# A change to a kernel

A Trainium2 kernel in raw Bass. Each change is traced through the code before it is run; then its result is given, and at the end why.

## The inputs

From the reference program:

~~~python
D_MODEL = 1024
BATCH = 1
SEQ = 256
DEPTH = 1
HEAD_DIM = 64
MIX_WIDTH = D_MODEL
A_WIDTH = D_MODEL // 4
A_HEADS = A_WIDTH // HEAD_DIM
A_DK = HEAD_DIM
A_DV = HEAD_DIM
B_WIDTH = D_MODEL // 2
B_BLOCKS = B_WIDTH // HEAD_DIM
B_CONV = 4
LRU_C = 8.0
C_WIDTH = MIX_WIDTH - A_WIDTH - B_WIDTH
C_HEADS = C_WIDTH // HEAD_DIM
C_DV = HEAD_DIM
C_DK = C_DV // 2
C_GATE_RANK = 16
C_GATE_NORM = 16.0
CHUNK = 64
D_FF = 2688
FFN_CONV = 3
EPS = 1e-6
F_FLOOR = 1e-20
IN_SIZES = (A_HEADS * A_DK, A_HEADS * A_DK, A_HEADS * A_DV, A_HEADS * A_DV,
            B_WIDTH, B_WIDTH,
            C_HEADS * C_DK, C_HEADS * C_DK, C_WIDTH, C_WIDTH, C_GATE_RANK)
IN_SPLITS = tuple(int(s) for s in np.cumsum(IN_SIZES)[:-1])
IN_COLS = int(sum(IN_SIZES))
DEPTH_2 = 2
BLK = 128
GRID_W = 64
WIN_HEADS = 4
WIN_KV_HEADS = 2
WINDOW = 128
MLA_HEADS = 4
MLA_Q_RANK = 256
MLA_KV_RANK = 128
MLA_NOPE = 64
MLA_ROPE = 32
MLA_V = 64
AX_HEADS = 4
AX_KV_HEADS = 2
DIFF_HEADS = 4
DIFF_QK = 32
def setup_inputs(seed=0):
    out = dict(first_inputs(seed))
    for name, value in second_inputs(seed + 1).items():
        if name != "x":
            out[name + "_2"] = value
    return out
def setup_inputs(seed=0):
    import zlib
    import numpy as np
    out = dict(_drawn_inputs(seed))
    spreads = {}
    factors = {'hgrn_norm': 3.765,
     'rg_b_a': 8.0,
     'rg_b_x': 4.866,
     'gla_b_gate': 4.128,
     'gla_norm': 3.719,
     'win_sink_2': 8.0,
     'mla_q_norm_2': 8.0,
     'mla_kv_norm_2': 8.0,
     'ax_q_norm_2': 8.0,
     'ax_k_norm_2': 8.0,
     'diff_subln_2': 8.0}
    for name, (base, spread) in spreads.items():
        noise = np.random.default_rng([zlib.crc32(name.encode()), seed]).standard_normal(out[name].shape)
        drawn = base * np.exp(spread * noise) if base else spread * noise
        out[name] = jnp.asarray(drawn.astype(out[name].dtype))
    for name, factor in factors.items():
        out[name] = (out[name] * factor).astype(out[name].dtype)
    return out
~~~

## The kernel

This version passes the check below. Parts that the changes do not touch are left out, as marked.

~~~python
from contextlib import ExitStack
import numpy as np
import concourse.bass as bass
from concourse import mybir
from concourse.alu_op_type import AluOpType as ALU
F32 = mybir.dt.float32
BF16 = mybir.dt.bfloat16
I32 = mybir.dt.int32
F32R = mybir.dt.float32r
ACT = mybir.ActivationFunctionType
X = mybir.AxisListType.X
P = 128
S = 256
M = S // P
D = 1024
KD = D // P
HALF = 512
# ... lines 18 to 35 left out
WIN_Q, WIN_K, WIN_V = 0, 256, 384
MLA_Q, MLA_KV, MLA_KR = 512, 768, 896
AX_Q, AX_K, AX_V = 928, 1184, 1312
DF_Q, DF_K, DF_V = 1440, 1696, 1952
NOPE, ROPE = 64, 32
DFF2 = 2816
FT2 = DFF2 // P
# ... lines 43 to 53 stand in the diff
FFN_FIRST = [sum(FFN_TILES[:f]) for f in range(len(FFN_TILES))]
TAIL = 4
RING = 4
DOWN_LAG = (2, 1)
T_ORDER = [A_Q, A_F, C_Q, B_X, B_X + 256, B_G, B_G + 256]
TOK_ORDER = [A_I, A_G, C_V, C_G]
CHUNKS = ([("t", 0, j) for j in range(len(T_ORDER))] + [("tok", 0, j) for j in range(len(TOK_ORDER))]
          + [("out", 0, j) for j in range(4)] + [("ffn", 0, j) for j in range(FT1)])
for _l in range(LAYERS):
    CHUNKS += [("ffn", 1 + 2 * _l, j) for j in range(FT2)]
    CHUNKS += [("in2", _l, j) for j in range(len(IN2_CHUNKS))] + [("out2", _l, j) for j in range(4)]
    CHUNKS += [("ffn", 2 + 2 * _l, j) for j in range(FT2)]
CHUNK_NO = {c: i for i, c in enumerate(CHUNKS)}
# ... lines 67 to 69 left out
PAR_AT = {name: sum(n for _, n in PARS[:i]) for i, (name, _) in enumerate(PARS)}
N_PAR = sum(n for _, n in PARS)
GAINS = [("ax_q_norm_2", 64), ("ax_k_norm_2", 64), ("diff_subln_2", 64), ("win_sink_2", 4), ("lam", 128), ("init", 2)]
KINDS = ["win", "ax", "dif", "mla"]
SLOTS = [(kind, m, pr) for kind in KINDS for m in range(M) for pr in range(4 if kind == "dif" else 2)]
UNITS = [(kind, m, pr) for kind in KINDS for m in range(M) for pr in range(2)]
SLOTS_OF = [[v for v in range(len(SLOTS)) if SLOTS[v][:2] == (kind, m) and (SLOTS[v][2] // 2 if kind == "dif" else SLOTS[v][2]) == pr]
# ... lines 77 to 87 left out
OUT_PAIRS = {"out": ((2, 4), (0, 6)), "out2": ((0, 4), (2, 6))}
PROB_RING = 4
# ... lines 90 to 122 left out
        self.sem, self.n, self.at, self.counted = sem, 0, {}, False
    def one(self, event=None, by=1):
        self.n += by
        self.at[event] = self.n
        return by
# ... lines 128 to 134 left out
def program(nc, A, C, out):
    ctx = ExitStack()
    with ctx:
        def sb(name, shape, dt=F32):
            return ctx.enter_context(nc.sbuf_tensor(name, shape, dt))
        bank = [ctx.enter_context(nc.psum_tensor(f"bank{i}", [P, HALF], F32)) for i in range(8)]
# ... lines 141 to 154 left out
        wt_high, wt_low_v, wt_low_p = signal("weights_high"), signal("weights_low_vector"), signal("weights_low_pool")
        dn_high, dn_low = signal("down_high"), signal("down_low")
        t_done, tok_done = signal("feature_product_done"), signal("token_product_done")
# ... lines 158 to 163 left out
        x_added, var_done, dev_done, scale_done = (signal(n) for n in ("x_added", "variance_done", "deviation_done", "scale_done"))
        normed_a, normed_v = signal("normed_scalar"), signal("normed_vector")
        h_turned = signal("h_transposed")
        h_high, h_low = signal("h_high"), signal("h_low")
# ... lines 168 to 195 left out
        st_gu = [sb(f"st_gu{i}", [P, KD * WCOLS]) for i in range(2)]
        hi_gu = [sb(f"hi_gu{i}", [P, KD * WCOLS], F32R) for i in range(2)]
        lo_gu = [sb(f"lo_gu{i}", [P, KD * WCOLS], F32R) for i in range(2)]
        st_dn = [sb(f"st_dn{i}", [P, D]) for i in range(2)]
        x = sb("x", [P, M, D])
        n = sb("n", [P, M, D])
        xT = sb("xT", [P, KD, 2, S], F32R)
        xTh, xTl = xT[:, :, 0, :], xT[:, :, 1, :]
        at_down = -(-nc.sbuf_base // 32) * 32
        hi_out3 = sb("hi_out3", [P, KD * WCOLS], F32R)
        lo_out3 = sb("lo_out3", [P, KD * WCOLS], F32R)
        at_proj = -(-nc.sbuf_base // 32) * 32
        proj = sb("proj", [P, M, IN2])
        def over(name, width, offset):
            return nc.alloc_sbuf_tensor_at(name, [P, width], F32R, offset=offset)
        hi_out2, lo_out2 = over("hi_out2", KD * WCOLS, at_proj), over("lo_out2", KD * WCOLS, at_proj + 4 * KD * WCOLS)
        hi_dn = [over(f"hi_dn{i}", D, (at_down, at_proj)[i // 2] + 4 * D * (i % 2)) for i in range(RING)]
        lo_dn = [over(f"lo_dn{i}", D, (at_down, at_proj)[i // 2] + 4 * (KD * WCOLS + D * (i % 2))) for i in range(RING)]
# ... lines 214 to 219 left out
        zeros = sb("zeros", [P, HALF], BF16)
# ... lines 221 to 224 left out
        gb = sb("gb", [P, 2, D])
# ... lines 226 to 231 left out
        gbo = sb("gbo", [P, M, D])
# ... lines 233 to 256 left out
        def all_partitions(ap1d, width):
            return ap1d.rearrange("(a n) -> a n", a=1).to_broadcast([P, width])
        c = Carve()
        o_tok = n
        ig = proj[:, :, 0:D]
# ... lines 262 to 265 left out
        ks = c(2, 3, S)
        zf = ks[:, 0, 0:2, :]
# ... lines 268 to 272 left out
        sil = n[:, :, HALF:D]
        spl, lb, oml, lbt = c(4), c(2), c(2), c(2)
        lr, wup = c(S), c(P)
        xpv = proj[:, :, D:D + 2 * (S + 4)].rearrange("p m (b s) -> p m b s", b=2)
# ... lines 277 to 280 left out
        wab = [t_[:, :, :].rearrange("p a b -> p (a b)").rearrange("p (b j) -> p b j", b=4) for t_ in (nonlin, act32)]
# ... lines 282 to 306 left out
        gains = c2(sum(width for _, width in GAINS))
        hq = c2(M, 16)
        hr = hq[:, :, 8:16]
        SCALE_A, SCALE_B, SCALE_C, SCALE_D = HD ** -0.5, (NOPE + ROPE) ** -0.5, HD ** -0.5, 32 ** -0.5
        gv, at = {}, 0
        for name, width in GAINS:
            gv[name] = gains[:, at:at + width]
            at += width
        lr_st, lr_hi, lr_lo = (t_[:, 0:KD * LR_RANK] for t_ in (st_dn[0], hi_dn[0], lo_dn[0]))
        wuq3 = st_dn[0][:, 0:768].rearrange("p (k n) -> p k n", k=2)
        wukv2 = st_dn[1][:, 0:HALF]
# ... lines 318 to 321 left out
        v_of = {"win": (proj, PWIN_V), "mla": (n, 768), "ax": (proj, PAX_V), "dif": (proj, PDF_V)}
        om = [gbo[:, m, :] for m in range(M)]
        def slot_smalls(v):
            return [small[:, 4 + PROB_RING * w + v % PROB_RING, 0:2] for w in range(4)]
        def pair_smalls(v):
            at = v % PROB_RING
            return [small[:, 4 + PROB_RING * w + at:4 + PROB_RING * w + at + 2, 0:2] for w in range(4)]
        def prob_bank(u):
            return bank[7 if UNITS[u][0] == "mla" else 3]
# ... lines 331 to 341 stand in the diff
        low_by_pool = {CHUNK_NO["t", 0, 0]} | {CHUNK_NO["out2", l, 1] for l in range(LAYERS)}
        def outside_ring(c):
            kind, _, j = CHUNKS[c]
            return kind in ("out", "out2") and j >= 2 or kind == "in2" and j == 2
        def third_place(c):
            return CHUNKS[c][0] != "in2" and CHUNKS[c][2] == 2
        def high_of(c):
# ... lines 349 to 366 stand in the diff
            if heads is None:
                return [tuple(split_view(t_, c) for t_ in tensors)]
            staged = tensors[0][:, :].rearrange("p (k a b d) -> p b k a d", k=KD, a=heads, b=2)
            kept = [t_[:, :].rearrange("p (k b a d) -> p b k a d", k=KD, a=heads, b=2) for t_ in tensors[1:]]
            return [(staged[:, b], *(t_[:, b] for t_ in kept)) for b in range(2)]
# ... lines 372 to 378 stand in the diff
                return IN2_CHUNKS[j]
            return [({"t": T_ORDER, "tok": TOK_ORDER}[kind][j], width_of(c))]
        def half_source(c, i):
            kind, st, j = CHUNKS[c]
            w = A["w_out"][0] if kind == "out" else A["w_out_2"][st]
            b0 = OUT_PAIRS[kind][j // 2][i]
            return w[b0 * P:(b0 + 2) * P, (j % 2) * HALF:(j % 2 + 1) * HALF].rearrange("(k p) n -> p k n", p=P)
        def pair_source(c, w):
            _, f, j = CHUNKS[c]
# ... lines 388 to 401 left out
        def wait_low(eng, c):
            s = wt_low_p if c in low_by_pool else wt_low_v
            eng.wait_ge(s.sem, s[c])
# ... lines 405 to 415 left out
        def wait_used(eng, c):
            kind, st, j = CHUNKS[c]
            if kind == "ffn":
                eng.wait_ge(up_done.sem, up_done[tile_no(st, j)])
            elif kind == "t" or kind == "in2" and j in FEATURES2:
                eng.wait_ge(t_done.sem, t_done[c, 1 if width_of(c) == WCOLS else 0])
            else:
                eng.wait_ge(tok_done.sem, tok_done[c, 0 if kind == "out2" and j == 0 else 1])
        def hT_quad(t_, m, q):
            return t_[:, 4 * q:4 * q + 4, m * P:(m + 1) * P]
        NORMS = [(1.0, EPS1, False, None), (1.0, EPS1, False, ("out", 0)), (1.0, EPS1, False, ("ffn", 0))]
        for l in range(LAYERS):
            for st in (("ffn", 1 + 2 * l), ("out2", l), ("ffn", 2 + 2 * l)):
# ... lines 429 to 438 left out
        def wait_summed(eng, i, m, h):
# ... lines 440 to 442 left out
            else:
                eng.wait_ge(tok_done.sem, tok_done[CHUNK_NO[kind, st, 2 + h], m])
        def sync_program(sp):
            def load_cols(c):
# ... lines 447 to 449 left out
                if CHUNKS[c][0] in ("out", "out2"):
                    for i in range(2):
                        sp.dma_start(cols_view(st_gu[c % 2], c)[:, 2 * i:2 * i + 2, :], half_source(c, i)).then_inc(ld.sem, ld.dma(c if i else None))
                    return
                for c0, width in pieces_of(c):
                    sp.dma_start(cols_view(st_gu[c % 2], c)[:, :, at:at + width], cols_source(c, c0, width)).then_inc(
                        ld.sem, ld.dma(c if at + width == width_of(c) else None))
                    at += width
# ... lines 458 to 474 left out
            def norm_rows(i):
                sp.wait_ge(normed_v.sem, normed_v[i - 1, 1, 1])
                if i == 2:
                    sp.dma_start(gb[:, 0, :], all_partitions(A["norm_final"], D)).then_inc(norm_rows_loaded.sem, norm_rows_loaded.dma(i))
                else:
                    for w, name in enumerate(("ln_g_2", "ln_b_2")):
                        sp.dma_start(gb[:, w, :], all_partitions(A[name][(i - 3) // 3, (i - 3) % 3], D)).then_inc(
# ... lines 482 to 538 left out
            sp.dma_start(gb[:, 0, :], all_partitions(A["norm_ffn"][0], D)).then_inc(norm_rows_loaded.sem, norm_rows_loaded.dma(1))
            ffn_first_loads(0)
            sp.wait_ge(h_low.sem, h_low[1, 1, 1])
            ffn_loads(0)
            for l in range(LAYERS):
                ffn_first_loads(1 + 2 * l)
                ffn_loads(1 + 2 * l)
                for j in range(len(IN2_CHUNKS)):
# ... lines 547 to 551 left out
                for j in range(2):
                    load_cols(CHUNK_NO["out2", l, j])
                norm_rows(4 + 3 * l)
                for j in range(2, 4):
                    load_cols(CHUNK_NO["out2", l, j])
                ffn_first_loads(2 + 2 * l)
                if l + 1 < LAYERS:
                    sp.wait_ge(h_low.sem, h_low[("mix", l), 1, 1])
                    layer_vectors(l + 1)
                ffn_loads(2 + 2 * l)
            for m in range(M):
                for h in range(2):
                    sp.wait_ge(normed_v.sem, normed_v[LAST, m, h])
                    sp.dma_start(out[0, m * P:(m + 1) * P, h * HALF:(h + 1) * HALF], x[:, m, h * HALF:(h + 1) * HALF]).then_inc(
                        stored.sem, stored.dma((m, h)))
            sp.wait_ge(stored.sem, stored[1, 1])
        def pool_program(pool):
            def weights_low(c):
                pool.wait_ge(wt_high.sem, wt_high[c])
                for staged, high, low in split_views([st_gu[c % 2], high_of(c), low_of(c)], c):
# ... lines 572 to 579 left out
            def k_factors(lev):
# ... lines 581 to 588 left out
                pool.tensor_tensor(ks[:, z], gk, e3, ALU.mult).then_inc(k_decayed.sem, k_decayed.one(lev))
# ... lines 590 to 594 left out
            def axial_gains(l, m):
                axh = proj[:, m, PAX_Q:PAX_Q + 384].rearrange("p (h d) -> p h d", d=HD)
# ... lines 597 to 616 left out
            def axial_rotation(l, m):
                rp = rope[:, m, :].rearrange("p (a b) -> p a b", a=6)
                axh = proj[:, m, PAX_Q:PAX_Q + 384].rearrange("p (h d) -> p h d", d=HD)
# ... lines 620 to 623 left out
            def key_rotation(l, m):
# ... lines 625 to 628 left out
                pool.tensor_copy(mkk[:, m, :, 64:96], bc(proj[:, m, PKR:PKR + 32], 1, 4)).then_inc(own_p.sem, own_p.one())
# ... lines 630 to 647 left out
        def tensor_program(pe):
# ... lines 649 to 659 left out
            def fill(b, count):
                for _ in range(count):
                    pe.matmul(bank[b][:, :], zeros[:, 0:P], zeros[:, :], start=True, stop=True, skip_group_check=True)
            def wait_h(event, m, k):
                if k % 4 == 0:
                    pe.wait_ge(h_low.sem, h_low[event, m, k // 4])
# ... lines 666 to 676 left out
            def t_block(c, z, b, first=False):
                hv, lv = (t_[c % 2][:, :].rearrange("p (k n) -> p k n", k=KD)[:, :, z * P:(z + 1) * P] for t_ in (hi_gu, lo_gu))
                if first:
                    pe.wait_ge(wt_high.sem, wt_high[c])
                    for k in range(KD):
                        if k % 2 == 0:
                            pe.wait_ge(h_high.sem, h_high[0, k // 2])
                        pe.matmul(bank[b][:, 0:S], hv[:, k, :], xTh[:, k, :], start=k == 0, stop=False)
                    for k in range(KD):
                        if k % 2 == 0:
                            pe.wait_ge(h_low.sem, h_low[0, k // 2])
                        pe.matmul(bank[b][:, 0:S], hv[:, k, :], xTl[:, k, :], start=False, stop=False)
                    wait_low(pe, c)
                    for k in range(KD):
                        i = pe.matmul(bank[b][:, 0:S], lv[:, k, :], xTh[:, k, :], start=False, stop=k == KD - 1)
                else:
                    wait_low(pe, c)
                    for k in range(KD):
                        i = mm3(bank[b][:, 0:S], (hv[:, k, :], lv[:, k, :]), (xTh[:, k, :], xTl[:, k, :]), k == 0, k == KD - 1)
                i.then_inc(t_done.sem, t_done.one((c, z)))
            def token_half(c, m, o, event=None):
                hv, lv = cols_view(high_of(c), c), cols_view(low_of(c), c)
                ms_ = slice(m * P, (m + 1) * P)
                wait_low(pe, c)
                for k in range(KD):
                    if event is not None:
                        wait_h(event, m, k)
                    i = mm3(o, (xTh[:, k, ms_], xTl[:, k, ms_]), (hv[:, k, :], lv[:, k, :]), k == 0, k == KD - 1)
                i.then_inc(tok_done.sem, tok_done.one((c, m)))
            def token_chunk(c, out_of):
                for m in range(M):
                    token_half(c, m, out_of(m))
            def gate_up(f, j, event=None):
                g, c = tile_no(f, j), CHUNK_NO["ffn", f, j]
                gate, up = bank[4 + g % 2], bank[6 + g % 2]
                hv, lv = pair_view(high_of(c), c), pair_view(low_of(c), c)
                wait_low(pe, c)
                for w, b, done in ((0, gate, gate_done), (1, up, up_done)):
                    for k in range(KD):
# ... lines 716 to 718 left out
                        pe.matmul(b[:, :], hv[:, w, k, :], xT[:, k, :, :].rearrange("p a b -> p (a b)"), start=k == 0, stop=k == KD - 1,
                                  skip_group_check=True)
                    for k in range(KD):
                        i = pe.matmul(b[:, 0:S], lv[:, w, k, :], xTh[:, k, :], start=False, stop=k == KD - 1, skip_group_check=True)
# ... lines 723 to 729 left out
            def gate_up_tokens(f, j, m, event=None, turned=None):
                g, c = tile_no(f, j), CHUNK_NO["ffn", f, j]
                o = bank[(4, 6)[m] + g % 2][:, 0:S].rearrange("p (w n) -> p w n", w=2)
                hv, lv = pair_view(high_of(c), c), pair_view(low_of(c), c)
                ts = slice(m * P, (m + 1) * P)
                wait_low(pe, c)
                for k in range(KD):
# ... lines 737 to 740 left out
                    i = mm3(o, (xTh[:, k, ts], xTl[:, k, ts]), (hv[:, :, k, :], lv[:, :, k, :]), k == 0, k == KD - 1)
                done = tok_gate_up if m == 0 else up_done
                i.then_inc(done.sem, done.one(g))
            def down(f, j, m):
# ... lines 745 to 749 left out
                for h in range(2):
                    hs, ts = slice(h * HALF, (h + 1) * HALF), slice(m * P, (m + 1) * P)
                    i = mm3(bank[2 * m + h][:, :], (actTh[:, t, ts], actTl[:, t, ts]), (hi_dn[t][:, hs], lo_dn[t][:, hs]),
# ... lines 753 to 757 left out
            def ffn(f, i, src):
                tail = range(FFN_TILES[f] - TAIL, FFN_TILES[f])
                turn(src, i, 0)
                idle = 6 + tile_no(f, 0) % 2
                fill(idle, 4)
                if f == 0:
                    fill(idle, 6)
                    turn(src, i, 1)
                    fill(idle, 5)
                else:
                    gate_up_tokens(f, 0, 0, i)
                    gate_up_tokens(f, 1, 0)
                    fill(idle, 1)
                    turn(src, i, 1)
                    fill(idle, 4)
# ... lines 773 to 790 left out
            fill(2, 5)
# ... lines 792 to 806 left out
            for k in range(KD):
                ks_ = slice(k * LR_RANK, (k + 1) * LR_RANK)
                i = mm3(bank[6][0:LR_RANK, 0:S], (lr_hi[:, ks_], lr_lo[:, ks_]), (xTh[:, k, :], xTl[:, k, :]), k == 0, k == KD - 1)
# ... lines 810 to 814 left out
            def chunk(j):
# ... lines 816 to 824 left out
                else:
# ... lines 826 to 831 left out
                    token_chunk(c, lambda m: bank[6 + m][:, 0:WCOLS])
            def slot_of(b, r, pr):
                return (2 * pr + b, r * P) if b < 2 else (2 + b, pr * P)
            def scores(lev, pr, kt, qt, narrow=(False, True)):
                qq, kk = (gq, gk) if lev == 0 else (qs[:, lev % 2], ks[:, lev % 2])
                for b, r in ((0, 0), (1, 0), (0, 1), (1, 1), (0, 2), (2, 0), (1, 2), (3, 0)):
# ... lines 838 to 840 left out
                    bk, c0 = slot_of(b, r, pr)
                    i = pe.matmul(bank[bk][:, c0:c0 + P], kk[base:base + rws, blk, kt * P:(kt + 1) * P],
# ... lines 843 to 845 left out
            def outputs(m, part, vt):
                if part == 1:
                    pe.matmul(bank[6 + m][:, :], zeros[:, 0:P], zeros[:, :], start=True, stop=False, skip_group_check=True)
                for b in range(4):
                    for r, (head, _, _, _) in enumerate(BANK_HEADS[b]):
                        v0 = (head * HD) if head < 4 else 512 + (head - 4) * HD
                        i = pe.matmul(bank[6 + m][:, head * HD:(head + 1) * HD], scoreT[:, part, BANK_SLOT[b] + r, :], ig[:, vt, v0:v0 + HD],
                                      start=(part == 0), stop=(part != 1), skip_group_check=True)
                i.then_inc(o_done.sem, o_done.one((m, part)))
# ... lines 855 to 865 left out
            for lev in range(LEV_N):
# ... lines 867 to 874 left out
                else:
                    pe.wait_ge(tok_copied_a.sem, tok_copied_a[10, 1])
                    fill(7, 4)
                    pe.wait_ge(selected.sem, selected[lev - 1, 1, 0])
                    scores(lev, 0, 0, 1, (False,))
                    fill(7, 3)
# ... lines 881 to 890 left out
            def out_part(m, h, q):
                cn = CHUNK_NO["out", 0, 2 * q + h]
                hv, lv = cols_view(high_of(cn), cn), cols_view(low_of(cn), cn)
                ts = slice(m * P, (m + 1) * P)
                wait_low(pe, cn)
                for kk, k in enumerate(((2, 3, 4, 5), (0, 1, 6, 7))[q]):
                    i = mm3(bank[2 * m + h][:, :], (xTh[:, k, ts], xTl[:, k, ts]), (hv[:, kk, :], lv[:, kk, :]), q == 0 and kk == 0, q == 1 and kk == 3,
                            skip_group_check=True)
                i.then_inc(tok_done.sem, tok_done.one((cn, m)))
            fill(5, 4)
# ... lines 901 to 910 left out
            out_part(*early[3], 0)
            pe.wait_ge(mix_low.sem, mix_low[3])
            for m in range(M):
                for h in range(2):
                    out_part(m, h, 1)
# ... lines 916 to 931 stand in the diff
                    cn = CHUNK_NO["in2", l, c]
                    if c == 2:
                        pe.wait_ge(h_low.sem, h_low[i, 1, z])
                    else:
                        wait_projected(pe, l, c - 1, z)
                    if c not in FEATURES2:
                        token_half(cn, z, bank[6 + z][:, 0:width_of(cn)])
                        return
                    hv, lv = cols_view(high_of(cn), cn), cols_view(low_of(cn), cn)
                    wait_low(pe, cn)
                    for k in range(KD):
                        p = mm3(bank[6 + z][:, 0:S], (hv[:, k, z * P:(z + 1) * P], lv[:, k, z * P:(z + 1) * P]), (xTh[:, k, :], xTl[:, k, :]), k == 0, k == KD - 1)
                    p.then_inc(t_done.sem, t_done.one((cn, z)))
                def axial_turn(w):
                    if w == 0:
                        pe.wait_ge(h_low.sem, h_low[i, 0, 1])
# ... lines 948 to 950 left out
                    for b in range(2 - w):
                        for m in range(M):
                            src = proj[:, m, PAX_Q + b * P:PAX_Q + (b + 1) * P] if w == 0 else proj[:, m, PAX_K:PAX_K + P]
                            t = pe.transpose(bank[5][:, (2 * b + m) * P:(2 * b + m + 1) * P], src, ident[:, :])
# ... lines 955 to 964 left out
                def up_projection(m, w):
# ... lines 966 to 972 left out
                    ts = slice(m * P, (m + 1) * P)
                    if w == 0:
                        for b in range(2):
                            t = pe.matmul(bank[5][:, 0:384], cT[:, b, ts], wuq3[:, b, :], start=(b == 0), stop=(b == 1))
                    else:
                        t = pe.matmul(bank[5][:, :], cT[:, 2, ts], wukv2, start=True, stop=True)
                    t.then_inc(up_proj.sem, up_proj.one((l, m, w)))
                def latent_turn(w, p0):
# ... lines 981 to 985 left out
                    src = (mq, mkk)[w]
                    for z in range(2):
                        for m in range(M):
                            t = pe.transpose(bank[5][0:96, (2 * z + m) * P:(2 * z + m + 1) * P], src[:, m, p0 + z, :], ident[:, :])
                    t.then_inc(qk_turned.sem, qk_turned.one((l, "mla", w, p0)))
                def logits(v0):
                    for v in (v0, v0 + 1):
                        if BANK_BEFORE[v] is not None:
                            pe.wait_ge(exp_ok.sem, exp_ok[l, BANK_BEFORE[v]])
                        elif LOGIT_BANK[v] == 6:
# ... lines 996 to 1002 stand in the diff
                            wait_projected(pe, l, c, z)
                    if v0 == FIRST_SLOT["dif"]:
                        for c, z in ((6, 0), (6, 1), (7, 0), (7, 1)):
                            wait_projected(pe, l, c, z)
                    if v0 == FIRST_SLOT["ax"]:
# ... lines 1008 to 1010 left out
                    kind, m, _ = SLOTS[v0]
                    ts = slice(m * P, (m + 1) * P)
# ... lines 1013 to 1019 left out
                    for z in range(2):
                        for v in (v0, v0 + 1):
                            pr = SLOTS[v][2]
                            if kind == "mla":
                                q_, k_ = mlaq[0:96, 2 * pr + z, ts], mlak[0:96, 2 * pr + z, :]
                            elif kind == "dif":
                                rows_ = slice(32 * pr, 32 * pr + 32)
                                q_, k_ = difq[rows_, z, ts], difk[rows_, z, :]
                            else:
                                rows_ = slice(64 * pr, 64 * pr + 64)
                                q_, k_ = (winq, axq)[kind == "ax"][rows_, z, ts], (wink, axk)[kind == "ax"][rows_, :]
# ... lines 1031 to 1033 left out
                def probabilities(u):
                    kind, _, _ = UNITS[u]
# ... lines 1036 to 1041 left out
                    elif u == FIRST_UNIT["mla"]:
                        pe.wait_ge(h_low.sem, h_low[("mix", l), 1, 0])
                    else:
                        pe.wait_ge(prob_copied.sem, prob_copied[l, u - 1])
                    for b in range(2 * M):
                        if kind == "dif":
                            src = pb[:, SLOTS_OF[u][b // M] % PROB_RING, (b % M) * P:(b % M + 1) * P]
                        else:
                            src = pb[:, SLOTS_OF[u][0] % PROB_RING, b * P:(b + 1) * P]
                        t = pe.transpose(prob_bank(u)[:, b * P:(b + 1) * P], src, ident[:, :])
                    t.then_inc(prob_turned.sem, prob_turned.one((l, u)))
                def weighted(u):
                    kind, m, pr = UNITS[u]
                    pe.wait_ge(prob_copied.sem, prob_copied[l, u])
                    if u == 0:
                        pe.wait_ge(h_low.sem, h_low[i, 0, 0])
# ... lines 1058 to 1072 left out
                def turn_mix(m, q):
                    if q == 0:
# ... lines 1075 to 1077 left out
                        else:
                            pe.wait_ge(h_low.sem, h_low[("mix", l), 0, 0])
# ... lines 1080 to 1086 left out
                def out_part(m, h, q, blocks=range(KD // 2)):
                    cn = CHUNK_NO["out2", l, 2 * q + h]
                    hv, lv = cols_view(high_of(cn), cn), cols_view(low_of(cn), cn)
                    ts = slice(m * P, (m + 1) * P)
                    wait_low(pe, cn)
                    pe.wait_ge(h_low.sem, h_low[("mix", l), m, q])
                    for kk in blocks:
                        k = 4 * q + kk
                        p = mm3(bank[2 * m + h][:, :], (xTh[:, k, ts], xTl[:, k, ts]), (hv[:, kk, :], lv[:, kk, :]), k == 0, k == KD - 1, skip_group_check=True)
                    if blocks[-1] == KD // 2 - 1:
                        p.then_inc(tok_done.sem, tok_done.one((cn, m)))
# ... lines 1098 to 1147 left out
        def scalar_program(act):
            def weights_high(c):
# ... lines 1150 to 1153 left out
                for staged, high in split_views([st_gu[c % 2], high_of(c)], c):
                    i = act.activation(high, staged, ACT.Copy)
                i.then_inc(wt_high.sem, wt_high.one(c))
# ... lines 1157 to 1161 left out
            def turned_high(event, m, quads=(0, 1)):
                for q in quads:
                    act.wait_ge(h_turned.sem, h_turned[event, m, q])
                    act.activation(hT_quad(xTh, m, q), turn_bank(event, m, q)[:, :].rearrange("p (a b) -> p a b", a=4), ACT.Copy).then_inc(
                        h_high.sem, h_high.one((event, m, q)))
            def first_norm():
                for m in range(M):
# ... lines 1169 to 1172 left out
                    for q in ((0, 1) if m == 0 else (1,)):
                        qs_ = slice(q * HALF, (q + 1) * HALF)
# ... lines 1175 to 1180 left out
                for j in range(KD // 2):
                    act.wait_ge(h_turned.sem, h_turned[0, j])
                    for z in range(2):
                        i = act.activation(xTh[:, 2 * j + z, :], bank[4 + j][:, z * S:(z + 1) * S], ACT.Copy, scale=col("norm_mix", 2 * j + z))
                    i.then_inc(h_high.sem, h_high.one((0, j)))
            def deviation(i, m):
                for h in range(2):
                    act.wait_ge(x_added.sem, x_added[i, m, h])
                    junk, xs = (act32, nonlin)[h][:, :, :].rearrange("p a b -> p (a b)"), x[:, m, h * HALF:(h + 1) * HALF]
# ... lines 1190 to 1196 left out
                act.activation(sd[:, m:m + 1], ms[:, m:m + 1], ACT.Sqrt, scale=1.0 / D).then_inc(dev_done.sem, dev_done.one((i, m)))
# ... lines 1198 to 1221 left out
            def first_downs(f):
                if f % 2 == 0:
                    last = CHUNK_NO["out" if f == 0 else "out2", 0 if f == 0 else (f - 2) // 2, 3]
                    act.wait_ge(tok_done.sem, tok_done[last, 1])
                for j in range(2):
                    down_weights_high(tile_no(f, j))
            def ffn(f):
# ... lines 1229 to 1250 left out
                for j in range(by_tokens, tiles):
# ... lines 1252 to 1265 left out
                    follows = CHUNK_NO["ffn", f, j] + 2 < len(CHUNKS)
# ... lines 1267 to 1322 left out
            def half_chunk(j, z):
# ... lines 1324 to 1329 left out
                else:
                    act.wait_ge(tok_done.sem, tok_done[c, z])
                    act.activation(ig[:, z, (j - 4) * 256:(j - 3) * 256], bank[6 + z][:, 0:WCOLS], ACT.Copy).then_inc(
# ... lines 1333 to 1337 left out
            def lru_gates(g):
                dst, bias = ((ra, "rg_b_a"), (gi, "rg_b_x"))[g]
                for pair in range(2):
                    act.wait_ge(lru_gated.sem, lru_gated[g, pair])
                    for b in (2 * pair, 2 * pair + 1):
                        i = act.activation(dst[:, b, :], bank[6 + pair][:, (b % 2) * S:(b % 2 + 1) * S], ACT.Sigmoid, bias=col(bias, b))
                    i.then_inc(lru_gate_ok.sem, lru_gate_ok.one((g, pair)))
            def head_squares(m, part, sq):
                act.wait_ge(o_done.sem, o_done[m, part])
# ... lines 1347 to 1349 left out
                act.activation(sq[:, 0:HALF], bank[6 + m][:, :], ACT.Square).then_inc(heads_squared.sem, heads_squared.one(m))
# ... lines 1351 to 1398 left out
            act.wait_ge(tok_done.sem, tok_done[10, 1])
            act.activation(xTh[:, 2:6, :], gi, ACT.Copy).then_inc(lru_high.sem, lru_high.one(0))
# ... lines 1401 to 1407 left out
            for j, dst in enumerate((0, 1, 6, 7)):
                act.wait_ge(heads_turned.sem, heads_turned[j])
                act.activation(xTh[:, dst, :], bank[4 + j][:, 0:S], ACT.Copy, scale=head_gain(j)).then_inc(heads_high.sem, heads_high.one(j))
            weights_high(CHUNK_NO["out", 0, 3])
            act.preload_act_table(ACT.Sqrt)
            norm_behind_out(1, 0)
            first_downs(0)
            ffn(0)
# ... lines 1416 to 1422 stand in the diff
                        dst, src = copied_views(b, l, c, z)
                        p = act.activation(dst, src, ACT.Copy)
                    elif c == 5 or c == 3:
                        at = z if c == 5 else 2
                        act.activation(cT[:, at, :], b[:, 0:S], ACT.Copy, scale=lat_gain[:, at:at + 1])
                        p = act.activation(sqT[:, at, :], b[:, 0:S], ACT.Square)
                    else:
                        dst, scale = {2: (winq, SCALE_A), 6: (difq, SCALE_D), 7: (difk, 1.0)}[c]
                        p = act.activation(dst[:, z, :], b[:, 0:S], ACT.Copy, scale=scale)
                    p.then_inc(proj_a.sem, proj_a.one((l, c, z)))
                def exponentials(v):
                    kind, m, pr = SLOTS[v]
                    nm, sm, _, ex = slot_smalls(v)
# ... lines 1436 to 1442 left out
                        for z in range(2):
                            p = act.activation(ex[:, z:z + 1], nm[:, z:z + 1], ACT.Exp, bias=gv["win_sink_2"][:, 2 * pr + z:2 * pr + z + 1])
                    p.then_inc(exp_ok.sem, exp_ok.one((l, v)))
                def probabilities(u):
                    act.wait_ge(prob_turned.sem, prob_turned[l, u])
# ... lines 1448 to 1454 stand in the diff
                act.activation(hr[:, :, 2:8], hr[:, :, 2:8], ACT.Sqrt).then_inc(axial_dev.sem, axial_dev.one(l))
                weights_high(CHUNK_NO["in2", l, 4])
                project(2, 1)
                act.wait_ge(lam_sum.sem, lam_sum[l])
                act.activation(lexp, lsum, ACT.Exp).then_inc(lam_exp.sem, lam_exp.one(l))
                project(3, 1)
                weights_high(CHUNK_NO["in2", l, 5])
                exponentials(0)
                project(4, 1)
                weights_high(CHUNK_NO["in2", l, 6])
                split_after = {1: ("in2", l, 7), 3: ("in2", l, 8), 5: ("out2", l, 0), 7: ("out2", l, 1), 12: ("out2", l, 2), 13: ("out2", l, 3)}
                units = len(UNITS)
                for s in range(units):
# ... lines 1468 to 1472 left out
                    if s < len(BESIDE) and by_scalar(*BESIDE[s]):
                        project(*BESIDE[s])
# ... lines 1475 to 1505 left out
        def vector_program(dve):
            def weights_low(c):
                if c in low_by_pool:
                    return
                dve.wait_ge(wt_high.sem, wt_high[c])
                for staged, high, low in split_views([st_gu[c % 2], high_of(c), low_of(c)], c):
# ... lines 1512 to 1519 left out
            def turned_low(event, m, quads=(0, 1)):
                for q in quads:
                    dve.wait_ge(h_high.sem, h_high[event, m, q])
                    dve.tensor_tensor(hT_quad(xTl, m, q), turn_bank(event, m, q)[:, :].rearrange("p (a b) -> p a b", a=4),
                                      hT_quad(xTh, m, q).bitcast(F32), ALU.subtract).then_inc(h_low.sem, h_low.one((event, m, q)))
            def add(i, m, h):
                xs = x[:, m, h * HALF:(h + 1) * HALF]
                wait_summed(dve, i, m, h)
                dve.scalar_tensor_tensor(out=xs, in0=xs, scalar=NORMS[i][0], in1=bank[2 * m + h][:, :], op0=ALU.mult, op1=ALU.add,
                                         accum_out=row_sum[:, m, h:h + 1]).then_inc(x_added.sem, x_added.one((i, m, h)))
            def centre(i, m):
                dve.wait_ge(x_added.sem, x_added[i, m, 1])
                if NORMS[i][2]:
                    dve.tensor_scalar(minus_mean[:, m:m + 1], row_sum[:, m, 0:1], row_sum[:, m, 1:2], -1.0 / D, ALU.add, ALU.mult).then_inc(
                        mean_done.sem, mean_done.one((i, m)))
            def statistics(i, m, h):
                dve.bn_stats(stats[:, m, h, :], x[:, m, h * HALF:(h + 1) * HALF]).then_inc(own_v.sem, own_v.one())
            def variance(i, m):
                one = slice(m, m + 1)
# ... lines 1539 to 1545 left out
                else:
                    dve.wait_ge(squares_summed.sem, squares_summed[i, m])
                    k = dve.tensor_scalar(ms[:, one], square_sum[:, m, 0:1], square_sum[:, m, 1:2], NORMS[i][1] * D, ALU.add, ALU.add)
                k.then_inc(var_done.sem, var_done.one((i, m)))
            def normalize(i, m):
                one = slice(m, m + 1)
                halves = [(h, slice(h * HALF, (h + 1) * HALF)) for h in range(2)]
# ... lines 1553 to 1605 left out
            def first_norm():
                def scales(m):
                    one = slice(m, m + 1)
# ... lines 1609 to 1621 left out
                dve.tensor_scalar(n[:, 1, 0:HALF], x[:, 1, 0:HALF], rs[:, 1:2], None, ALU.mult).then_inc(normed_v.sem, normed_v.one((0, 1, 0)))
                for j in range(KD // 2):
                    dve.wait_ge(h_high.sem, h_high[0, j])
                    for z in range(2):
                        zs = slice(z * S, (z + 1) * S)
                        i = dve.scalar_tensor_tensor(out=xTl[:, 2 * j + z, :], in0=bank[4 + j][:, zs], scalar=col("norm_mix", 2 * j + z), in1=xTh[:, 2 * j + z, :].bitcast(F32),
                                                     op0=ALU.mult, op1=ALU.subtract)
                    i.then_inc(h_low.sem, h_low.one((0, j)))
# ... lines 1630 to 1632 left out
            def ffn(f):
                tiles = FFN_TILES[f]
                by_tokens = BY_TOKENS if f else 0
                def product_tokens(j, m):
                    g, ts = tile_no(f, j), slice(m * P, (m + 1) * P)
                    dve.wait_ge(nonlin_done.sem, nonlin_done[g, m])
                    dve.scalar_tensor_tensor(out=act32[:, g % 2, ts], in0=nonlin[:, g % 2, ts], scalar=0.5, in1=bank[(4, 6)[m] + g % 2][:, P:2 * P],
# ... lines 1640 to 1657 left out
                for j in range(by_tokens, tiles):
# ... lines 1659 to 1678 left out
                    follows = CHUNK_NO["ffn", f, j] + 2 < len(CHUNKS)
# ... lines 1680 to 1747 left out
            def factors(lev, src, dst, done):
# ... lines 1749 to 1751 left out
                dve.tensor_tensor(dst[:, lev % 2], src, e3, ALU.mult).then_inc(done.sem, done.one(lev))
# ... lines 1753 to 1778 left out
            def head_sums(m, sq):
                dve.wait_ge(heads_squared.sem, heads_squared[m])
                dve.tensor_reduce(hsum[:, m, :], sq[:, 0:HALF].rearrange("p (h d) -> p h d", d=HD), X, ALU.add).then_inc(own_v.sem, own_v.one())
            def gated(m):
                dve.wait_ge(gate_silu.sem, gate_silu[m])
                dve.wait_ge(heads_squared.sem, heads_squared[m])
                dve.tensor_tensor(o_tok[:, m, 0:HALF], bank[6 + m][:, :], sil[:, m, :], ALU.mult).then_inc(own_v.sem, own_v.one())
            decays(1)
            for lev in range(LEV_N - 1):
# ... lines 1788 to 1792 left out
                if lev == 0:
                    factors(1, gq, qs, q_decayed)
                    factors(1, gk, ks, k_decayed)
# ... lines 1796 to 1823 left out
            dve.tensor_tensor(xTl[:, 2:6, :], gi, xTh[:, 2:6, :].bitcast(F32), ALU.subtract).then_inc(mix_low.sem, mix_low.one("lru"))
# ... lines 1825 to 1834 left out
            for m in range(M):
                o3 = o_tok[:, m, 0:HALF].rearrange("p (h d) -> p h d", d=HD)
                dve.tensor_tensor(o3, o3, bc(hrs[:, m, :], 2, HD), ALU.mult).then_inc(heads_ok.sem, heads_ok.one(m))
            weights_low(CHUNK_NO["out", 0, 2])
            for j, dst in enumerate((0, 1, 6, 7)):
                dve.wait_ge(heads_high.sem, heads_high[j])
                dve.scalar_tensor_tensor(out=xTl[:, dst, :], in0=bank[4 + j][:, 0:S], scalar=head_gain(j), in1=xTh[:, dst, :].bitcast(F32),
                                         op0=ALU.mult, op1=ALU.subtract).then_inc(mix_low.sem, mix_low.one(j))
            weights_low(CHUNK_NO["out", 0, 3])
            norm_behind_out(1, 0)
            first_downs(0)
            ffn(0)
# ... lines 1847 to 1853 stand in the diff
                        p = dve.tensor_copy(*copied_views(b, l, c, z))
                    elif c == 3:
                        p = dve.tensor_copy(wink, b[:, 0:S])
                    else:
                        dst, scale = {2: (winq, SCALE_A), 6: (difq, SCALE_D), 7: (difk, 1.0)}[c]
                        p = dve.tensor_scalar(dst[:, z, :], b[:, 0:S], scale, None, ALU.mult)
                    p.then_inc(proj_v.sem, proj_v.one((l, c, z)))
                def axial_squares(m):
                    axh = proj[:, m, PAX_Q:PAX_Q + 384]
# ... lines 1863 to 1888 left out
                def reciprocals(u):
# ... lines 1890 to 1894 left out
                    if kind == "dif":
                        _, sm, rr, ratio = pair_smalls(first)
# ... lines 1897 to 1907 left out
                    _, sm, rr, ex = slot_smalls(first)
# ... lines 1909 to 1921 left out
                def turned_copy(event, dst, width, scale):
                    dve.wait_ge(qk_turned.sem, qk_turned[event])
                    p, b = dst.shape[0], bank[5][0:dst.shape[0], 0:width]
                    if len(dst.shape) == 3:
                        b = b.rearrange("p (a b) -> p a b", a=2)
                    dve.tensor_scalar(dst, b, scale, None, ALU.mult).then_inc(qk_copied.sem, qk_copied.one(event))
# ... lines 1928 to 1938 left out
                def subln():
# ... lines 1940 to 1942 left out
                    dve.tensor_scalar(hq[:, :, 0:4], hq[:, :, 0:4], gv["init"][:, 1:2], None, ALU.mult).then_inc(own_v.sem, own_v.one())
                    own()
                    for m in range(M):
                        d3 = om[m][:, 768:1024].rearrange("p (h d) -> p h d", d=HD)
                        dve.tensor_tensor(d3, d3, bc(hq[:, m, 0:4], 2, HD), ALU.mult).then_inc(own_v.sem, own_v.one())
                        own()
# ... lines 1949 to 1960 stand in the diff
                weights_low(CHUNK_NO["in2", l, 3])
                dve.wait_ge(axial_dev.sem, axial_dev[l])
                dve.reciprocal(hr[:, :, 2:8], hr[:, :, 2:8]).then_inc(axial_ok.sem, axial_ok.one(l))
                project(2, 0)
                weights_low(CHUNK_NO["in2", l, 4])
                lambda_and_sink()
                project(3, 0)
                maxima(0)
                weights_low(CHUNK_NO["in2", l, 5])
                project(4, 0)
                maxima(1)
                reciprocals(0)
                split_after = {0: ("in2", l, 6), 2: ("in2", l, 7), 4: ("in2", l, 8), 6: ("out2", l, 0), 12: ("out2", l, 2), 13: ("out2", l, 3)}
                units = len(UNITS)
                for s in range(units + 1):
# ... lines 1976 to 1988 left out
                    if s < len(BESIDE) and not by_scalar(*BESIDE[s]):
                        project(*BESIDE[s])
# ... lines 1991 to 2039 left out
def kernel(**inputs):
# ... lines 2041 to 2052 left out
    out = nc.dram_tensor("out", (1, S, D), F32, kind="ExternalOutput").ap()
# ... lines 2054 to 2056 left out
~~~

## The check

Each version is built for the chip and then run in the instruction-level simulator with its race detector on. The run must end, and the outputs must be finite and agree with the reference within bounds. A version can fail by a data race, a semaphore race, a deadlock, NaN or inf, wrong values, a read of memory that it has not written, or a refusal by the build. The simulator fills memory that was never written with NaN and refuses most reads of bytes that still belong to an earlier tile. The race detector takes semaphore waits and drains, with what follows from them, as order. Queue order serves between TensorE's matmuls and transposes, except in the row-tile case below; on another engine it does not order a compute instruction's write after an earlier compute instruction's read, whatever the distance. It also counts as data races, when nothing orders them, two engines on one PSUM bank and 32-partition quadrant, reads included; two matmuls from different row tiles of one tiling mode into one bank and quadrant; and two Pool instructions in which different Q7 cores both read or both write the same 16 partitions, the cores being counted from each operand's start partition. A wait on an engine's compute instruction covers its earlier compute instructions. Most reads of SBUF or PSUM bytes last written under another tensor's name are refused, padding included.

## Change 1, to the kernel above

~~~diff
--- before.py
+++ after.py
@@ -43,11 +43,13 @@
 EPS2 = 1e-5
 ALPHA = float((2 * LAYERS) ** 0.25)
 WCOLS = 256
-IN2_CHUNKS = [[(AX_Q, 256)], [(AX_K, 128), (MLA_KR, 32)], [(WIN_Q, 256)], [(WIN_K, 128), (MLA_KV, 128)],
+IN2_BY_HALF = [(MLA_KR, 96), (AX_Q + 128, 64), (AX_Q + 64, 64), (AX_Q + 192, 192)]
+IN2_CHUNKS = [IN2_BY_HALF, IN2_BY_HALF, [(WIN_Q, 256)], [(WIN_K, 128), (MLA_KV, 128)],
               [(WIN_V, 128), (AX_V, 128)], [(MLA_Q, 256)], [(DF_Q, 256)], [(DF_K, 256)], [(DF_V, 256)]]
 FEATURES2 = (2, 3, 5, 6, 7)
-TOKENS2 = {4: 0, 0: 256, 1: 512, 8: 672}
-PWIN_V, PAX_V, PAX_Q, PAX_K, PKR, PDF_V = 0, 128, 256, 512, 640, 672
+HALF_ROWS2 = (0, 1)
+TOKENS2 = {4: 0, 1: 256, 8: 672}
+PWIN_V, PAX_V, PKR, PAX_Q, PAX_K, PDF_V = 0, 128, 256, 288, 544, 672
 BESIDE = [(c, z) for c in range(5, len(IN2_CHUNKS)) for z in range(2)]
 FFN_TILES = [FT1] + [FT2] * (2 * LAYERS)
 BY_TOKENS = 2
@@ -331,11 +333,8 @@
         def by_scalar(c, z):
             return z == 1 or c == 5
         def copied_views(b, l, c, m):
-            dst, src = proj[:, m, TOKENS2[c]:TOKENS2[c] + width_of(CHUNK_NO["in2", l, c])], b[:, 0:width_of(CHUNK_NO["in2", l, c])]
-            if c == 0:
-                dst = dst.rearrange("p (b a d) -> p b a d", b=2, a=2)
-                src = src.rearrange("p (a b d) -> p b a d", a=2, b=2)
-            return dst, src
+            width = width_of(CHUNK_NO["in2", l, c])
+            return proj[:, m, TOKENS2[c]:TOKENS2[c] + width], b[:, 0:width]
         def wait_projected(eng, l, c, z):
             s = proj_a if by_scalar(c, z) else proj_v
             eng.wait_ge(s.sem, s[l, c, z])
@@ -349,18 +348,21 @@
             return (hi_out2 if third_place(c) else hi_out3) if outside_ring(c) else hi_gu[c % 2]
         def low_of(c):
             return (lo_out2 if third_place(c) else lo_out3) if outside_ring(c) else lo_gu[c % 2]
+        def by_half_rows(c):
+            kind, _, j = CHUNKS[c]
+            return kind in ("out", "out2") or kind == "in2" and j in HALF_ROWS2
         def width_of(c):
             kind, st, j = CHUNKS[c]
             if kind == "in2":
                 return sum(width for _, width in IN2_CHUNKS[j])
             return HALF if kind in ("out", "out2") else WCOLS
         def cols_view(t_, c):
-            k = KD // 2 if CHUNKS[c][0] in ("out", "out2") else KD
+            k = KD // 2 if by_half_rows(c) else KD
             return t_[:, :].rearrange("p (k n) -> p k n", k=k)[:, :, 0:width_of(c)]
         def pair_view(t_, c):
             return t_[:, :].rearrange("p (w k n) -> p w k n", w=2, k=KD)
         def split_view(t_, c):
-            return t_[:, :] if width_of(c) >= WCOLS else cols_view(t_, c)
+            return t_[:, :] if width_of(c) in (WCOLS, HALF) else cols_view(t_, c)
         def split_views(tensors, c):
             kind, _, j = CHUNKS[c]
             heads = {2: 2, 6: 4, 7: 4}.get(j) if kind == "in2" else None
@@ -372,7 +374,8 @@
         def cols_source(c, c0, width):
             kind, st, j = CHUNKS[c]
             w = {"t": A["w_in"][0], "tok": A["w_in"][0], "in2": A["w_in_2"][st]}[kind]
-            return w[:, c0:c0 + width].rearrange("(k p) n -> p k n", p=P)
+            rows_ = slice(j * (KD // 2) * P, (j + 1) * (KD // 2) * P) if by_half_rows(c) else slice(0, D)
+            return w[rows_, c0:c0 + width].rearrange("(k p) n -> p k n", p=P)
         def pieces_of(c):
             kind, st, j = CHUNKS[c]
             if kind == "in2":
@@ -916,16 +919,31 @@
             ffn(0, 1, n)
             def first_projections(l):
                 i = 3 + 3 * l
-                c = CHUNK_NO["in2", l, 0]
+                def part(j, m):
+                    c = CHUNK_NO["in2", l, j]
+                    hv, lv = cols_view(high_of(c), c), cols_view(low_of(c), c)
+                    o, ts = bank[m][:, 0:width_of(c)], slice(m * P, (m + 1) * P)
+                    ks = range(j * KD // 2, (j + 1) * KD // 2)
+                    pe.wait_ge(wt_high.sem, wt_high[c])
+                    pe.wait_ge(h_high.sem, h_high[i, m, j])
+                    for k in ks:
+                        pe.matmul(o, xTh[:, k, ts], hv[:, k - ks[0], :], start=k == 0, stop=False)
+                    pe.wait_ge(h_low.sem, h_low[i, m, j])
+                    for k in ks:
+                        pe.matmul(o, xTl[:, k, ts], hv[:, k - ks[0], :], start=False, stop=False)
+                    wait_low(pe, c)
+                    for k in ks:
+                        p = pe.matmul(o, xTh[:, k, ts], lv[:, k - ks[0], :], start=False, stop=k == KD - 1)
+                    p.then_inc(tok_done.sem, tok_done.one((c, m)))
                 turn(x, i, 0)
-                fill(7, 4)
-                token_half(c, 0, bank[0][:, 0:WCOLS], i)
-                fill(7, 3)
+                fill(7, 1)
+                for j in HALF_ROWS2:
+                    part(j, 0)
+                fill(7, 1)
                 turn(x, i, 1)
-                pe.wait_ge(x_added.sem, x_added[i, 1, 0])
-                token_half(c + 1, 0, bank[2][:, 0:width_of(c + 1)])
-                token_half(c, 1, bank[1][:, 0:WCOLS], i)
-                token_half(c + 1, 1, bank[3][:, 0:width_of(c + 1)])
+                fill(7, 1)
+                for j in HALF_ROWS2:
+                    part(j, 1)
             def mixers(l):
                 i = 3 + 3 * l
                 def half(c, z):
@@ -996,7 +1014,7 @@
                             wait_projected(pe, l, 8, 0)
                         else:
                             wait_projected(pe, l, 1, 0)
-                            wait_projected(pe, l, 0, 1)
+                            wait_projected(pe, l, 1, 1)
                     if v0 == FIRST_SLOT["win"]:
                         pe.wait_ge(slopes_ok.sem, slopes_ok["all"])
                         for c, z in ((2, 0), (2, 1), (3, 0)):
@@ -1416,7 +1434,7 @@
             norm(2)
             def mixers(l):
                 def project(c, z):
-                    cn, b = CHUNK_NO["in2", l, c], (bank[(0, 2)[c] + z] if c < 2 else bank[6 + z])
+                    cn, b = CHUNK_NO["in2", l, c], (bank[z] if c == 1 else bank[6 + z])
                     done = t_done if c in FEATURES2 else tok_done
                     act.wait_ge(done.sem, done[cn, z])
                     if c not in FEATURES2:
@@ -1448,7 +1466,6 @@
                     if u >= 2:
                         act.wait_ge(weighed.sem, weighed[l, u - 2])
                     act.activation(ptb[:, u % 2, :], prob_bank(u)[:, :], ACT.Copy).then_inc(prob_copied.sem, prob_copied.one((l, u)))
-                project(0, 1)
                 project(1, 1)
                 weights_high(CHUNK_NO["in2", l, 3])
                 act.wait_ge(axial_var.sem, axial_var[l])
@@ -1847,7 +1864,7 @@
             norm(2)
             def mixers(l):
                 def project(c, z):
-                    cn, b = CHUNK_NO["in2", l, c], (bank[(0, 2)[c] + z] if c < 2 else bank[6 + z])
+                    cn, b = CHUNK_NO["in2", l, c], (bank[z] if c == 1 else bank[6 + z])
                     done = t_done if c in FEATURES2 else tok_done
                     dve.wait_ge(done.sem, done[cn, z])
                     if c not in FEATURES2:
@@ -1949,12 +1966,9 @@
                         p = dve.tensor_tensor(d3, d3, bc(gv["diff_subln_2"], 1, 4), ALU.mult)
                     p.then_inc(sub_ok.sem, sub_ok.one(l))
                 weights_low(CHUNK_NO["in2", l, 2])
-                project(0, 0)
                 project(1, 0)
-                wait_projected(dve, l, 0, 0)
                 wait_projected(dve, l, 1, 0)
                 axial_squares(0)
-                wait_projected(dve, l, 0, 1)
                 wait_projected(dve, l, 1, 1)
                 axial_squares(1)
                 dve.tensor_scalar(hr[:, :, 2:8], hq[:, :, 2:8], 1.0 / HD, EPS2, ALU.mult, ALU.add).then_inc(axial_var.sem, axial_var.one(l))
~~~

### Trace

1. The diff in order.
- Constants: `IN2_CHUNKS[0]` and `[1]` become the same 416-column list, each to cover half the contraction rows. `TOKENS2` loses entry 0, and `PKR, PAX_Q, PAX_K` become 256, 288, 544.
- `copied_views`: the head reordering goes.
- New `by_half_rows`; `cols_view`, `split_view` and `cols_source` use it or the new width (buffers `st_gu`, `hi_gu`, `lo_gu`).
- `first_projections`: new `part(j, m)` accumulates in `bank[m][:, 0:416]`; the fills of bank 7 move, and the wait on `x_added[i, 1, 0]` goes.
- `logits`: a wait on `(0, 1)` becomes `(1, 1)`.
- Scalar and Vector `project`: bank is `bank[z]` for c == 1; the calls and waits for c == 0 go.

2. Columns. `MLA_KR` = 896 with width 96 covers 896..991: the 32 KR columns, then AX_Q head 0 (928..991). Next come AX_Q+128 (head 2), AX_Q+64 (head 1), and AX_Q+192 with width 192 (head 3, then AX_K at 1184..1311). The sum is 96+64+64+192 = 416. The removed rearrangement `"p (a b d) -> p b a d"` put the heads in order 0, 2, 1, 3, which is the order now loaded. In `proj`, KR is at 256..287, Q at 288..543, K at 544..671, and `PDF_V` is still 672. `axh` = `PAX_Q:PAX_Q + 384` ends at 672. The layout agrees.

3. Weight views. The tile has KD*WCOLS = 2048 columns. With k = 4 each row block has 512 columns, of which 0:416 are used. `split_view` sends width 416 to `cols_view`, so the unwritten columns 416..511 are not read. `cols_source` takes rows 0..511 for j = 0 and 512..1023 for j = 1, giving four k blocks and a destination of [P, 4, width]. Widths 256 and 512 keep the flat view. Are all four pieces awaited? The event `c` is recorded on the piece where `at + width == width_of(c)`, at 416, so the final count includes all four.

4. `part(j, m)` by hand. j = 0, m = 0: k = 0..3, `hv[:, 0..3]`, start at k = 0, no stop. j = 1, m = 0: k = 4..7, `hv[:, k - 4]`, no start, stop at k = 7 in the low loop. 416 fp32 fit one 2 KiB bank. The `first_mm` of the group clears bank 0 once, and nothing else is issued to bank 0 between the two parts. Operands: the high weights wait on `wt_high`, `xTh` on `h_high[i, m, j]`, `xTl` on `h_low[i, m, j]`, `lv` on `wait_low`. Each read is covered.

5. Does dropping `x_added[i, 1, 0]` free a bank too early? `add(i, m, h)` reads `bank[2 * m + h]`. The old write went to bank 2, which belongs to (m=1, h=0). The new writes go to banks 0 and 1, which belong to m = 0, whose adds precede the normalisation that `h_high[i, 0, 0]` depends on. Closed by that chain. `part(j, 1)` in bank 1 is the same case.

6. Readers of banks 0 and 1. `project(1, z)` waits for `tok_done[cn, z]` of chunk 1, incremented by the last matmul of `part(1, z)`, which closes the group. Later logits wait for `(1, 0)` and `(1, 1)`, the Vector and Scalar copies of banks 0 and 1. `wait_used` for chunks 0 and 1 takes `tok_done[c, 1]`, incremented in `part(0, 1)` and `part(1, 1)`. These hold.

7. The fills. The old order was `turn(x, i, 0)`, `fill(7, 4)`, a token half, `fill(7, 3)`, `turn(x, i, 1)`, with no fill after the second turn. The new tail is:
`turn(x, i, 1)` / `fill(7, 1)` / `part(j, 1)`.
`fill` writes all of `bank[7][:, :]` with `start=True` and has no wait. Does bank 7 then hold a transpose still to be read?

8. The definition of `turn_bank` is left out, so the mapping has to follow from printed waits. In `mixers`, `half(2, z)` waits `h_low[i, 1, z]` before writing `bank[6 + z]`. As a data wait it is redundant, since TensorE has already waited for both quads of m = 1; it adds no order as a release either, but likely marks the release of bank 6 + z, which the transposes of (i, 1, z) occupied. Likewise `axial_turn(0)` waits `h_low[i, 0, 1]` before bank 5, and `weighted(0)` waits `h_low[i, 0, 0]`. This gives banks 4 and 5 for m = 0, and 6 and 7 for m = 1. The alternatives conflict with the old code: bank 0 held a live product, and bank 2 was written after the second turn without any `h_low[i, 1, ...]`.

9. Could the `ffn` pattern contradict this? There `fill(idle, ...)` with idle 6 or 7 does follow `turn(src, i, 1)`. But there, for f > 0, `gate_up_tokens` writes banks 4 and 5 between the turns, so those events likely use a different mapping; `turn_bank` takes the event as an argument. The pattern is safe in `ffn` and does not carry over to event 3 + 3l.

10. Run the event for l = 0, i = 3. PE transposes rows m = 1, quad 1, into bank 7 and increments `h_turned[3, 1, 1]`. Next on PE comes the fill: a matmul of zeros by zeros over bank 7. Scalar `turned_high` waits only on `h_turned[3, 1, 1]` and then reads bank 7; Vector `turned_low` waits on `h_high[3, 1, 1]` and reads bank 7 again. PE waits on neither before the fill; its first wait on them is inside `part(1, 1)`, after it. The write and both reads are unordered. The Trainium skill's PSUM page says that a TensorE write and another engine's read on one bank and quadrant at once collide, and that matmuls land in issue order, so the fill also replaces the transposes with zeros.

11. The other fills. `fill(7, 1)` after `turn(x, i, 0)` and the one before `turn(x, i, 1)` precede the bank 7 transposes on the same engine, and m = 0 lives in banks 4 and 5. Those two are harmless.

12. Weighing. Layout, views, accumulation and the released banks trace clean. The fill after the second turn is unordered on every schedule against the Scalar and Vector reads of bank 7, and the race detector counts that before any comparison of values; wrong values would be the consequence if it did not. The remaining doubt is the unprinted `turn_bank`. The forecast is a data race on bank 7.

Verdict before the run: it fails with a data race (chance of passing: 10 in 100).

### Result

The version failed with a data race.

~~~text
PsumBankConflict: PSUM bank conflict (core 0): Activation READ(bank7) and the earlier PE WRITE(bank7) both use PSUM bank 7, partitions 0-31, and nothing orders them: the earlier instruction is PE instruction #2888 and engine Activation is only synchronized with PE instructions through #2887.
Prior Instruction I-3215 :  PE Matmult out=[dt.float32@bank7_set:[[512, 128], [1, 512]]] in=[dt.bfloat16@zeros_set:[[512, 128], [1, 512]], dt.bfloat16@zeros_set:[[512, 128], [1, 128]]] start_tensor_calc=True stop_tensor_calc=True tile_size=(128, 128) tile_position=(0, 0) 
Current Instruction I-9324 : ACT Activation wait:S[h_transposed]>=16 out=[dt.float32r@xT_set+2176:[[4096, 128], [512, 4], [1, 128]]] in=[dt.float32@bank7_set:[[512, 128], [1, 512]], 0, 1, 0] func=ActivationFunctionType.Copy  update:S[h_high]++1
~~~

## Trying a fix

Step 10 found this fault. PE #2888 (I-3215, `zeros` by `zeros` over all of bank7) is the one-matmul `fill(7, 1)` after `turn(x, i, 1)`; Activation I-9324, with `h_transposed` >= 16, is `turned_high`, ordered only through PE #2887. The repair moves that fill to bank 1.

~~~diff
--- before.py
+++ after.py
@@ -942,5 +942,5 @@
                 fill(7, 1)
                 turn(x, i, 1)
-                fill(7, 1)
+                fill(1, 1)
                 for j in HALF_ROWS2:
                     part(j, 1)
~~~

Bank 7 keeps its transposes until both reads. Bank 1 was last read by the add of (i, 0, 1), before the rows m = 0 were turned, and `part(0, 1)` overwrites it next with `start` at k = 0, so the zeros leave nothing behind. No count or space changes. The remaining risk is a later fault, in left-out waits on the new projections or in values, that the early stop hid. Chance of passing: 87 in 100.

The patched version passed the check.

The run confirms that moving this one fill off bank 7 suffices for the check, though the patched version was not run on a chip. The patch cures the fault, adds no wait and keeps the fill. "So the zeros leave nothing behind" is too wide: `part(0, 1)` rewrites columns 0 to 415, and zeros stay in 416 to 511, which `copied_views` does not read. That the add of `(i, 0, 1)` comes before the rows m = 0 are turned rests on left-out lines of `normalize` and `turn`; the passing run supports it.

## Why change 1 failed

The rule is in the check's text and on the Trainium skill's PSUM page: two engines may not use one bank and 32-partition quadrant without order between them. Before the change no fill stood behind the second turn; the next matmuls went to banks 2, 1 and 3, and bank 7 waited for `h_low[i, 1, z]` in `half`.

The hazard is real on a chip: the PSUM page says such a collision raises `PSUM_COLLISION` and readers mostly get wrong data. Even without overlap, a fill landing first leaves zeros in place of the transposes (not run).

The trace in hindsight. Step 10 decided it: a fill with no wait, behind the turn whose bank Scalar still has to read. Step 8 inferred the left-out `turn_bank` from the waits in `half`, `axial_turn` and `weighted` and from the old code's banks, and step 9 from the banks that `gate_up_tokens` writes. The message settles bank 7 for rows m = 1, quad 1: its output starts at element 2176 of `xT`, which is 4 * 512 + 128, and covers four blocks of 128 columns. That `ffn` uses a different mapping stays inferred. Step 10's Vector read of bank 7 is equally unordered but is not the reported pair. The pass of the patched version supports the simulator-level closings of steps 2 to 6.

To carry over. When a filler matmul is moved or added, check that every access of another engine to its PSUM bank and quadrants is ordered against it. Behind a transpose that another engine copies out, either the filler goes to a different bank or quadrant that is free, or TensorE waits for the copies first.
